# A change to a kernel

A Trainium2 kernel in raw Bass. Each change is traced through the code before it is run; then its result is given, and at the end why.

## The inputs

From the reference program:

~~~python
D_MODEL = 1024
BATCH = 1
SEQ = 1024
DEPTH = 2
DEC_BATCH = 8
DEC_SEQ = 1
PAST_LEN = 256
PAGE_SIZE = 128
N_EVEN = (DEPTH + 1) // 2
N_ODD = DEPTH // 2
MIX_WIDTH = D_MODEL
A_WIDTH = MIX_WIDTH // 2
A_GROUPS = 4
A_GROUP_DIM = A_WIDTH // A_GROUPS
A_CHUNK = 128
B_HEADS = 4
B_HEAD_DIM = (MIX_WIDTH // 2) // B_HEADS
B_WIDTH = B_HEADS * B_HEAD_DIM
B_CONV = 4
B_CHUNK = 64
C_HEADS = 8
C_HEAD_DIM = MIX_WIDTH // (2 * C_HEADS)
C_VDIM = 2 * C_HEAD_DIM
C_QBLOCK = 128
D_FF = ((8 * D_MODEL // 3 + 127) // 128) * 128
FFN_CONV = 3
EPS = 1e-6
EVEN_IN = 2 * A_WIDTH + 4 * B_WIDTH + 2 * B_HEADS
EVEN_SPLITS = [A_WIDTH, 2 * A_WIDTH, 2 * A_WIDTH + 3 * B_WIDTH, 2 * A_WIDTH + 4 * B_WIDTH, 2 * A_WIDTH + 4 * B_WIDTH + B_HEADS]
ODD_IN = 3 * MIX_WIDTH
kernel_name = "hybrid_gmlp_gdn_diffattn_step"
~~~

The reference program's inputs, by name, type and shape:

~~~text
x_prompt: float32 [1, 1024, 1024]
x_sample: float32 [8, 1, 1024]
cache_k: float32 [1, 20, 128, 8, 2, 64]
cache_v: float32 [1, 20, 128, 8, 128]
page_table: int32 [8, 2]
state_gdn: float32 [1, 8, 4, 128, 128]
state_gdn_conv: float32 [1, 8, 3, 1536]
state_ffn_conv: float32 [2, 8, 2, 2816]
norm_mix_pre: float32 [2, 1024]
norm_mix_post: float32 [2, 1024]
norm_ffn_pre: float32 [2, 1024]
norm_ffn_post: float32 [2, 1024]
w_in_even: float32 [1, 1024, 3080]
a_v_norm: float32 [1, 512]
a_w_s: float32 [1, 4, 128, 128]
a_b_s: float32 [1, 4, 128]
b_conv_w: float32 [1, 4, 1536]
b_a_log: float32 [1, 4]
b_dt_bias: float32 [1, 4]
b_out_norm: float32 [1, 128]
w_out_even: float32 [1, 1024, 1024]
w_in_odd: float32 [1, 1024, 3072]
c_lambda: float32 [1, 4, 64]
c_subln: float32 [1, 128]
w_out_odd: float32 [1, 1024, 1024]
w_ffn_gate: float32 [2, 1024, 2816]
w_ffn_up: float32 [2, 1024, 2816]
w_ffn_conv: float32 [2, 3, 2816]
b_ffn_conv: float32 [2, 2816]
w_ffn_down: float32 [2, 2816, 1024]
~~~

## The kernel

This version passes the check below. Parts that the changes do not touch are left out, as marked.

~~~python
import math
from contextlib import ExitStack
import numpy as np
import concourse.bass as bass
from concourse import mybir
ALU = mybir.AluOpType
ACT = mybir.ActivationFunctionType
F32 = mybir.dt.float32
F32R = mybir.dt.float32r
I32 = mybir.dt.int32
AX_X = mybir.AxisListType.X
P = 128
D = 1024
KD = D // P
PROMPT = 1024
SAMPLES = 8
# ... lines 17 to 23 left out
HEADS_C = 8
EPS = 1e-6
MASKED = -1e30
PAGES = 2
PAST = PAGES * P
# ... lines 29 to 52 left out
    dist = (np.arange(PROMPT) - (PROMPT - P))[None, :] - i[:, None]
# ... lines 54 to 56 left out
    head = (i // SAMPLES) % HEADS_C
# ... lines 58 to 63 left out
    def __init__(self, eng, sem, base=0):
        self.eng, self.sem, self.base, self.n = eng, sem, base, 0
# ... lines 66 to 89 left out
        self.squared, self.split, self.added = sem(name + "_squared"), sem(name + "_split"), sem(name + "_added")
        self.sq, self.sqh, self.sql, self.onesr, self.ps, self.r = sq, sqh, sql, onesr, ps, r
# ... lines 92 to 111 left out
    steps.done(act.activation(out, sums, ACT.Ln, scale=scale, bias=eps_col))
    return act.activation(out, out, ACT.Exp, scale=-0.5)
def stage_load_x(nc, T, x_prompt, x_sample, gains, consts):
    with ExitStack() as ctx:
        sb = lambda n, s, d=F32: ctx.enter_context(nc.sbuf_tensor("ld_" + n, s, d))
        sem = lambda n: nc.alloc_semaphore("ld_" + n)
        xin, xs, grow = sb("xin", [P, 2, D]), sb("xs", [SAMPLES, D]), sb("grow", [8, D])
        const_in, small_in, landed = sem("const_in"), sem("small_in"), [sem("landed0"), sem("landed1")]
        turned, moved = [sem("turned0"), sem("turned1")], [sem("moved0"), sem("moved1")]
        small_turned, prepared = sem("small_turned"), sem("prepared")
        src = x_prompt.rearrange("b (t p) d -> (b t) p d", p=P)
# ... lines 123 to 166 left out
def stage_norm(nc, T, name, post_row, pre_row, x_scratch, want_h=True):
    with ExitStack() as ctx:
        sb = lambda n, s, d=F32: ctx.enter_context(nc.sbuf_tensor(name + n, s, d))
        sem = lambda n: nc.alloc_semaphore(name + n)
# ... lines 171 to 245 left out
            def _(pool):
                for k in range(KD if want_h else 0):
                    pool.wait_ge(hi_done, k + 1)
                    pool.tensor_tensor(T.hl[:, k, :], sq[:, k % 2, :], T.hh[:, k, :], ALU.subtract).then_inc(lo_done, 1)
            @block.tensor
            def _(pe):
                if post:
                    for k in range(KD):
                        ss1.tensor(pe, k, k == 0, k == KD - 1)
                for k in range(KD if want_h else 0):
                    ss2.tensor(pe, k, k == 0, k == KD - 1)
def stage_project(nc, T, name, w, m_tiles, out_scratch=None, tail=None):
    BODY = 4
    n_iter = m_tiles // BODY
    with ExitStack() as ctx:
        sb = lambda n, s, d=F32: ctx.enter_context(nc.sbuf_tensor(name + n, s, d))
        sem = lambda n: nc.alloc_semaphore(name + n)
# ... lines 263 to 280 left out
                def load(i):
                    for b in range(2):
                        sp.wait_ge(lo[2 * b + 1], i)
                        sp.dma_start(raw[b], wk[:, :, bass.ds((2 * i + b) * 256, 256)]).then_inc(landed[b], 16)
                def store(j, i):
                    if out_scratch is not None:
                        sp.wait_ge(moved[j], i + 1)
                        sp.dma_start(rows[bass.ds(BODY * i + j, 1), :, :].rearrange("a p n -> p (a n)"),
                                     out[:, j % 2, :]).then_inc(stored[j], 16)
# ... lines 290 to 365 left out
def stage_ffn(nc, T, name, layer, w_gate, w_up, w_down, w_conv, b_conv, state, out_prompt, out_sample):
    ROWS = 2 * SAMPLES + 4
    with ExitStack() as ctx:
        sb = lambda n, s, d=F32: ctx.enter_context(nc.sbuf_tensor(name + n, s, d))
        sem = lambda n: nc.alloc_semaphore(name + n)
# ... lines 371 to 380 left out
        rows_in, turned, prm_done = sem("rows_in"), sem("turned"), sem("prm_done")
# ... lines 382 to 397 left out
            def _(sp):
                for b in range(SAMPLES):
                    sp.dma_start(rows[2 * b:2 * b + 2, :], state[layer, b]).then_inc(rows_in, 16)
                sp.dma_start(rows[2 * SAMPLES:2 * SAMPLES + 3, :], w_conv).then_inc(rows_in, 16)
                sp.dma_start(rows[2 * SAMPLES + 3:ROWS, :], b_conv).then_inc(rows_in, 16)
# ... lines 403 to 410 left out
            def _(dve):
                dve.memset(gate[:, 0:2], 0.0)
                dve.wait_ge(turned, 1)
                dve.tensor_copy(prm[:], T.ps[:, 6, 0:FT * ROWS].rearrange("p (t r) -> p t r", r=ROWS)).then_inc(prm_done, 1)
# ... lines 415 to 433 left out
                def split(s, g):
                    act.wait_ge(landed[s % 2], 16 * g + 16)
                    act.wait_ge(made[s], g)
                    act.activation(slot_h[s], raws[s % 2][:, :, P * (s // 2):P * (s // 2) + P],
                                   ACT.Copy).then_inc(hi[s], 1)
# ... lines 439 to 473 left out
                def split(s, g):
                    pool.wait_ge(hi[s], g + 1)
                    pool.tensor_tensor(slot_l[s], raws[s % 2][:, :, P * (s // 2):P * (s // 2) + P], slot_h[s],
                                              ALU.subtract).then_inc(lo[s], 1)
# ... lines 478 to 591 left out
            def _(pe):
                for t in range(FT):
                    ins = pe.transpose(flat[:, P * t:P * t + P], last[:, t, :], T.ident)
                ins.then_inc(keep_turned, 1)
            @block.vector
            def _(dve):
                dve.wait_ge(keep_turned, 1)
                dve.tensor_copy(kept_rows, flat[:, 0:FF]).then_inc(keep_moved, 1)
# ... lines 600 to 607 left out
    T = Trunk()
    sb = lambda n, s, d=F32: ctx.enter_context(nc.sbuf_tensor(n, s, d))
    T.ps = ctx.enter_context(nc.psum_tensor("ps", [P, 8, 512], F32))
    T.wraw, T.wh, T.wl = sb("wraw", [P, 6144]), sb("wh", [P, 6144], F32R), sb("wl", [P, 6144], F32R)
    T.con, T.onesr, T.eps = sb("con_sb", [P, 512]), sb("onesr", [P, P], F32R), sb("eps", [P, 1])
    T.ident = T.con[:, C_ID:C_ID + P]
    T.one = sb("one", [P, 1])
    T.gain = sb("gain", [P, KD, 8])
    T.acc = sb("acc", [P, KD, TOK])
# ... lines 617 to 619 left out
        self.ctx, self.nc, self.T, self.name = ExitStack(), nc, T, name
    def __enter__(self):
        self.T.hh = self.ctx.enter_context(self.nc.sbuf_tensor(self.name + "hi", [P, KD, TOK], F32R))
        self.T.hl = self.ctx.enter_context(self.nc.sbuf_tensor(self.name + "lo", [P, KD, TOK], F32R))
# ... lines 624 to 634 left out
            def _(act):
                for k in range(KD):
                    act.activation(T.hh[:, k, :], T.acc[:, k, :], ACT.Copy).then_inc(hi, 1)
            @block.vector
            def _(dve):
                for k in range(KD):
                    dve.wait_ge(hi, k + 1)
                    dve.tensor_tensor(T.hl[:, k, :], T.acc[:, k, :], T.hh[:, k, :], ALU.subtract).then_inc(lo, 1)
def stage_gmlp(nc, T, proj, v_gain, w_s, b_s, chunk_v):
    G = 4
    with ExitStack() as ctx:
        sb = lambda n, s, d=F32: ctx.enter_context(nc.sbuf_tensor("ga_" + n, s, d))
        sem = lambda n: nc.alloc_semaphore("ga_" + n)
        u, v, rstd = sb("u", [P, G, TOK]), sb("v", [P, G, TOK]), sb("rstd", [P, TOK])
        vt, mixed = sb("vt", [P, 2, G, P]), sb("mixed", [P, 2, G, P])
        wn, wt, bias = sb("wn", [P, G, P]), sb("wt", [P, G, P]), sb("bias", [P, G, P])
        w00, gain, incl = sb("w00", [P, G]), sb("gain", [P, G]), T.con[:, C_INCL:C_INCL + P]
        sm, cv = sb("sm", [P, G, SAMPLES]), sb("cv", [SAMPLES, G * P])
# ... lines 653 to 656 left out
        v_in, u_in, par_in, out_done = sem("v_in"), sem("u_in"), sem("par_in"), sem("out_done")
        v_act, u_act, rstd_done, act_own = sem("v_act"), sem("u_act"), sem("rstd_done"), sem("act_own")
        normed, w_turned, w_masked = sem("normed"), sem("w_turned"), sem("w_masked")
        turned, vt_moved, mixed_made, mix_moved = sem("turned"), sem("vt_moved"), sem("mixed_made"), sem("mix_moved")
# ... lines 661 to 754 left out
def head_norms(nc, T, name, tiles, scale, factor, after=None):
    n = len(tiles)
    with ExitStack() as ctx:
        sb = lambda s_, s, d=F32: ctx.enter_context(nc.sbuf_tensor(name + s_, s, d))
        sem = lambda s_: nc.alloc_semaphore(name + s_)
# ... lines 760 to 765 left out
        rooted, scaled, act_own = sem("rooted"), sem("scaled"), sem("act_own")
# ... lines 767 to 802 left out
def stage_conv_b(nc, T, proj, qkv, gates, w_conv, state, a_log, dt_bias, consts, out_prompt, out_sample):
    M = 3 * HEADS_B
    TAPS = 4
    ROWS = (TAPS - 1) * SAMPLES + TAPS
    KEEP = TAPS - 1 + SAMPLES
    W = M * P
    with ExitStack() as ctx:
        sb = lambda n, s, d=F32: ctx.enter_context(nc.sbuf_tensor("cb_" + n, s, d))
        sem = lambda n: nc.alloc_semaphore("cb_" + n)
# ... lines 812 to 819 left out
        rows_in, turned, prm_done, gates_in = sem("rows_in"), sem("turned"), sem("prm_done"), sem("gates_in")
# ... lines 821 to 824 left out
        mt = proj.rearrange("(m p) n -> m p n", p=P)
# ... lines 826 to 910 left out
            def _(act):
                with act.Fori(0, M // 2) as i:
                    for r in range(2):
                        act.wait_ge(conved, 2 * i + r + 1)
                        act.activation(one(qkv, 2 * i + r), conv[:, r, :], ACT.Silu).then_inc(silued, 1)
# ... lines 916 to 919 left out
            def _(pe):
                for t in range(M):
                    ins = pe.transpose(flat[:, P * t:P * t + P], last[:, t, :], T.ident)
                ins.then_inc(k_turned, 1)
            @block.vector
            def _(dve):
                dve.wait_ge(k_turned, 1)
                dve.tensor_copy(kept_rows, flat[:, 0:W]).then_inc(k_moved, 1)
# ... lines 928 to 934 left out
def stage_delta(nc, T, qkv, gates, consts, state_out):
    H = HEADS_B
    LV = 7
    with ExitStack() as ctx:
        sb = lambda n, s, d=F32: ctx.enter_context(nc.sbuf_tensor("gd_" + n, s, d))
        sem = lambda n: nc.alloc_semaphore("gd_" + n)
        masks, sel, cap = sb("masks", [P, LV, P]), sb("sel", [64, 8, P]), sb("cap", [P, P])
        tiles, rows = sb("tiles", [P, 3 * H, P]), sb("rows", [64, P])
# ... lines 943 to 946 left out
        bank = [T.ps[:, n, :].rearrange("p (h n) -> p h n", h=H) for n in range(8)]
# ... lines 948 to 952 left out
        staged, gates_spread, kv_turned, kk_made = sem("staged"), sem("gates_spread"), sem("kv_turned"), sem("kk_made")
# ... lines 954 to 960 left out
        o_made, o_moved, s_made, s_updated = sem("o_made"), sem("o_moved"), sem("s_made"), sem("s_updated")
# ... lines 962 to 964 left out
            def _(sp):
                sp.dma_start(masks[:], consts[:, C_LEVEL:C_LEVEL + LV * P].rearrange("p (l n) -> p l n", l=LV)
                             ).then_inc(con_in, 16)
                sp.dma_start(sel[:], consts[0:64, C_SEL:C_SEL + 8 * P].rearrange("p (l n) -> p l n", l=8)
                             ).then_inc(con_in, 16)
            @block.vector
            def _(dve):
                dve.memset(state[:], 0.0)
                dve.tensor_scalar(cap[:], T.con[:, C_INCL:C_INCL + P], -MASKED, MASKED, ALU.mult, ALU.add
                                  ).then_inc(cap_done, 1)
                dve.wait_ge(con_in, 32)
        with nc.Block() as block:
# ... lines 977 to 1035 left out
            def _(dve):
                with dve.Fori(0, NCHUNK) as c:
                    steps = Steps(dve, dve_own, 1 * c)
                    dve.wait_ge(s_made, c)
                    cols = bass.ds(P * c, P)
# ... lines 1041 to 1116 left out
            def _(sp):
                sp.wait_ge(s_updated, H * NCHUNK)
                sp.dma_start(state_out.rearrange("h d e -> d h e"), state[:]).then_inc(out_done, 16)
                sp.wait_ge(out_done, 16)
def stage_delta_sample(nc, T, qkv, gates, consts, state_in, state_out):
    H, B = HEADS_B, SAMPLES
    J = H * B
    with ExitStack() as ctx:
        sb = lambda n, s, d=F32: ctx.enter_context(nc.sbuf_tensor("gs_" + n, s, d))
        sem = lambda n: nc.alloc_semaphore("gs_" + n)
        sel, st, kq = sb("sel", [64, 8, P]), sb("st", [P, J, P]), sb("kq", [P, J, 2])
        beta, a, qk, prod, u, o, vs, srows = (sb(n, [P, J]) for n in "beta a qk prod u o vs srows".split())
        kt, ut = sb("kt", [J, P]), sb("ut", [J, P])
# ... lines 1130 to 1132 left out
        turned, ud_done, outer, st_new, out_done = sem("turned"), sem("ud_done"), sem("outer"), sem("st_new"), sem("out_done")
        with nc.Block() as block:
# ... lines 1135 to 1166 left out
            def _(act):
                act.wait_ge(spread, 1)
                act.activation(a[:], T.ps[:, 1, J:2 * J], ACT.Exp).then_inc(a_done, 1)
            @block.vector
            def _(dve):
# ... lines 1172 to 1193 left out
                dve.tensor_copy(kt[:], T.ps[0:J, 3, 0:P]).then_inc(ud_done, 1)
                steps.done(dve.tensor_copy(ut[:], T.ps[0:J, 3, P:2 * P]))
                dve.tensor_tensor(ud, over(ut[:], J), per_column(T.ident[0:J, 0:J], P), ALU.mult).then_inc(ud_done, 1)
                for half in range(2):
                    for n in range(16):
                        j = 16 * half + n
                        dve.wait_ge(outer, 4 * half + n // 4 + 1)
                        dve.scalar_tensor_tensor(out=st[:, j, :], in0=st[:, j, :], scalar=a[:, j:j + 1],
                                                 in1=T.ps[:, 4 + n // 4, P * (n % 4):P * (n % 4) + P],
                                                 op0=ALU.mult, op1=ALU.add).then_inc(st_new, 1)
def stage_gate_z(nc, T, proj, g_out):
    H = HEADS_B
    with ExitStack() as ctx:
# ... lines 1207 to 1211 left out
            def _(sp):
                sp.dma_start(z[:], proj.rearrange("(m p) n -> p m n", p=P)[:, 20:24, :]).then_inc(z_in, 16)
                sp.dma_start(gain[:], g_out.rearrange("(a b) -> a b", b=1)).then_inc(z_in, 16)
            @block.scalar
            def _(act):
                act.wait_ge(z_in, 32)
                act.activation(z[:], z[:], ACT.Silu).then_inc(zs, 1)
        head_norms(nc, T, "gz", [T.acc[:, H + h, :] for h in range(H)], 1.0 / P, lambda k: gain[:], lambda k: z[:, k, :])
# ... lines 1220 to 1232 left out
def stage_lambda(nc, T, nlam, subln_cols, subln_rows, c_lambda, c_subln):
    with ExitStack() as ctx:
        sem = lambda n: nc.alloc_semaphore("lm_" + n)
        lq = ctx.enter_context(nc.sbuf_tensor("lm_lq", [P, 4, 64], F32))
        pr = ctx.enter_context(nc.sbuf_tensor("lm_pr", [P, 2, 64], F32))
        sm = ctx.enter_context(nc.sbuf_tensor("lm_sm", [P, 2], F32))
        par_in, own, exped = sem("par_in"), sem("own"), sem("exped")
        with nc.Block() as block:
            @block.sync
            def _(sp):
                sp.dma_start(lq[:], c_lambda.rearrange("a d -> (a d)").partition_broadcast(P)).then_inc(par_in, 16)
                sp.dma_start(subln_rows, c_subln.partition_broadcast(P)).then_inc(par_in, 16)
                sp.dma_start(subln_cols, c_subln.rearrange("(a b) -> a b", b=1)).then_inc(par_in, 16)
            @block.vector
            def _(dve):
                steps = Steps(dve, own)
                dve.wait_ge(par_in, 48)
                steps.note(dve.tensor_scalar(subln_rows, subln_rows, 1.0 - LAM_INIT, None, ALU.mult))
                steps.note(dve.tensor_scalar(subln_cols, subln_cols, 1.0 - LAM_INIT, None, ALU.mult))
                steps.done(dve.tensor_tensor(pr[:], lq[:, 0:4:2, :], lq[:, 1:4:2, :], ALU.mult))
                steps.note(dve.tensor_reduce(sm[:], pr[:], AX_X, ALU.add))
                dve.wait_ge(exped, 1)
                dve.scalar_tensor_tensor(out=nlam, in0=sm[:, 1:2], scalar=-LAM_INIT, in1=sm[:, 0:1], op0=ALU.add,
                                         op1=ALU.subtract)
            @block.scalar
            def _(act):
                act.wait_ge(own, 4)
                act.activation(sm[:], sm[:], ACT.Exp).then_inc(exped, 1)
def stage_attention(nc, T, proj, consts, nlam, subln_rows, k_out, v_out):
# ... lines 1262 to 1286 stand in the diff
        w_turned, wt_moved, av_made, o_moved, squared = (sem(n) for n in "w_turned wt_moved av_made o_moved squared".split())
        logged, rooted, normed = sem("logged"), sem("rooted"), sem("normed")
        mt = proj.rearrange("(m p) n -> m p n", p=P)
# ... lines 1290 to 1295 stand in the diff
            def _(sp):
                sp.dma_start(dist[:], consts[:, C_DIST:C_DIST + PROMPT]).then_inc(con_in, 16)
                sp.dma_start(slope[:], consts[:, C_SLOPE:C_SLOPE + H]).then_inc(con_in, 16)
                sp.dma_start(half[:], consts[:, C_HALF:C_HALF + 2]).then_inc(con_in, 16)
            @block.vector
            def _(dve):
                dve.wait_ge(con_in, 48)
                dve.tensor_scalar(half[:], half[:], 64.0 ** -0.5, None, ALU.mult).then_inc(half_done, 1)
        with nc.Block() as block:
            @block.sync
            def _(sp):
# ... lines 1307 to 1468 stand in the diff
    N_POOL = cache_k.shape[0]
    with ExitStack() as ctx:
        sb = lambda n, s, d=F32: ctx.enter_context(nc.sbuf_tensor("as_" + n, s, d))
        sem = lambda n: nc.alloc_semaphore("as_" + n)
        xs = sb("xs", [P, 3 * H, B])
        xrows, qrow, qm = sb("xrows", [B, 3 * D]), sb("qrow", [B, D]), sb("qm", [B, D])
        table = sb("table", [1, B * PAGES], I32)
        page, prod, qb = sb("page", [P, PAGES, D]), sb("prod", [P, PAGES, D]), sb("qb", [P, D])
        sc, scp = sb("sc", [P, PAGES, B, 2 * H]), sb("scp", [P, PAGES, P])
        sbias, half, pair = sb("sbias", [P, PAST + 1]), sb("half", [P, 2]), sb("pair", [P, J])
        s, pn, pq = sb("s", [P, PAST + 1]), sb("pn", [P, 2, J]), sb("pq", [P, J])
        mx, sm, wcol = sb("mx", [P, 2]), sb("sm", [P, 2]), sb("wcol", [P, P])
        wk, wb, av, sq, rs = sb("wk", [P, PAGES, J]), sb("wb", [P, PAGES, H]), sb("av", [P, H, B]), sb("sq", [P, J]), sb("rs", [P, J])
        x_in, con_in, r_turned, r_moved, out_done = (sem(n) for n in "x_in con_in r_turned r_moved out_done".split())
        qm_done, qb_made, qb_moved, page_in, multiplied, reduced = (sem(n) for n in "qm_done qb_made qb_moved page_in multiplied reduced".split())
        own, t_made, s_moved, exped, p_turned, wc_done, wn_made = (sem(n) for n in "own t_made s_moved exped p_turned wc_done wn_made".split())
        v_in, wb_done, o_made, o_moved, own2, ss_made, rooted, act_own = (sem(n) for n in "v_in wb_done o_made o_moved own2 ss_made rooted act_own".split())
        ptab = sem("ptab")
        def load_page(sp, cache, dst, i, signal):
            for j in range(PAGES):
                n = sp.value_load(table[0:1, bass.ds(PAGES * i + j, 1)], min_val=0, max_val=N_POOL - 1)
                sp.dma_start(dst[:, j, :], cache[bass.ds(n, 1), :, :].rearrange("a p n -> p (a n)")).then_inc(signal, 16)
        with nc.Block() as block:
            @block.sync
            def _(sp):
# ... lines 1494 to 1496 left out
                sp.dma_start(half[:], consts[:, C_HALF:C_HALF + 2]).then_inc(con_in, 16)
# ... lines 1498 to 1504 left out
            def _(pe):
                pe.wait_ge(x_in, 16)
                flat = T.ps[0:B, 0:6, :].rearrange("r b n -> r (b n)")
                for m in range(3 * H):
                    ins = pe.transpose(flat[:, P * m:P * m + P], xs[:, m, :], T.ident)
# ... lines 1510 to 1517 left out
        with nc.Block() as block:
            @block.sync
            def _(sp):
                with sp.Fori(0, B) as b:
                    sp.wait_ge(multiplied, PAGES * b)
                    load_page(sp, cache_k, page, b, page_in)
            @block.vector
            def _(dve):
                with dve.Fori(0, B) as b:
                    dve.wait_ge(qb_made, b)
                    dve.tensor_scalar(qm[:], qrow[:], T.ident[0:B, bass.ds(b, 1)], None, ALU.mult).then_inc(qm_done, 1)
                    for j in range(PAGES):
                        dve.wait_ge(multiplied, PAGES * b + j + 1)
                        dve.tensor_reduce(sc[:, j, bass.ds(b, 1), :].rearrange("p a m -> p (a m)"),
                                          prod[:, j, :].rearrange("p (m d) -> p m d", d=64), AX_X, ALU.add
# ... lines 1533 to 1543 left out
            def _(act):
                with act.Fori(0, B) as b:
                    act.wait_ge(qb_made, b + 1)
                    act.wait_ge(multiplied, PAGES * b)
                    act.activation(qb[:], T.ps[:, 0:2, :].rearrange("p a n -> p (a n)"), ACT.Copy).then_inc(qb_moved, 1)
# ... lines 1549 to 1582 left out
            def _(act):
                act.wait_ge(s_moved, 1)
                act.activation(s[:], s[:], ACT.Exp, bias=mx[:, 1:2], accum_out=sm[:, 0:1]).then_inc(exped, 1)
# ... lines 1586 to 1599 left out
            def _(sp):
                with sp.Fori(0, B) as b:
                    sp.wait_ge(o_made, b)
                    load_page(sp, cache_v, page, b, v_in)
# ... lines 1604 to 1636 left out
            def _(pe):
                pe.wait_ge(own2, 3)
                pe.matmul(T.ps[:, 4, 0:J], T.con[:, C_ONE:C_ONE + P], sq[:], start=True, stop=True).then_inc(ss_made, 1)
            @block.scalar
            def _(act):
                steps = Steps(act, act_own)
                act.wait_ge(ss_made, 1)
                rsqrt_of(act, steps, rs[:], T.ps[:, 4, 0:J], 1.0 / P, T.eps[:]).then_inc(rooted, 1)
def mixer_odd(nc, T, proj, ins, outs, consts):
    with ExitStack() as ctx:
        nlam = ctx.enter_context(nc.sbuf_tensor("nlam", [P, 1], F32))
        cols = ctx.enter_context(nc.sbuf_tensor("subln_cols", [P, 1], F32))
        rows = ctx.enter_context(nc.sbuf_tensor("subln_rows", [P, P], F32))
# ... lines 1650 to 1657 left out
def stage_output(nc, T, y_prompt, y_sample):
    with ExitStack() as ctx:
        sb = lambda n, s, d=F32: ctx.enter_context(nc.sbuf_tensor("out_" + n, s, d))
        sem = lambda n: nc.alloc_semaphore("out_" + n)
        y, ys = sb("y", [P, 2, D]), sb("ys", [SAMPLES, D])
        turned, moved, stored, s_stored = sem("turned"), sem("moved"), [sem("stored0"), sem("stored1")], sem("s_stored")
        dst = y_prompt.rearrange("b (t p) d -> (b t) p d", p=P)
# ... lines 1665 to 1703 left out
        T = open_trunk(nc, ctx)
# ... lines 1705 to 1746 left out
    arrays, ins, outs = {}, {}, {}
# ... lines 1748 to 1750 left out
        ins[name] = nc.dram_tensor(f"in_{name}", a.shape, mybir.dt.from_np(a.dtype), kind="ExternalInput").ap()
# ... lines 1752 to 1758 left out
~~~

## The check

Each version is built for the chip and then run in the instruction-level simulator with its race detector on. The run must end, and the outputs must be finite and agree with the reference within bounds. A version can fail by a data race, a semaphore race, a deadlock, NaN or inf, wrong values, a read of memory that it has not written, or a refusal by the build. The simulator fills memory that was never written with NaN and refuses most reads of bytes that still belong to an earlier tile.

## Change 1, to the kernel above

~~~diff
--- before.py
+++ after.py
@@ -1262,25 +1262,41 @@
     H, NQ = HEADS_C, NCHUNK
     spans = [(i + 1) * P for i in range(NQ)]
     parts = [1 if s <= 512 else 2 for s in spans]
+    LEAD = 4
+    def ahead(h, p, i, d, more):
+        n = i + d
+        if n < 0 or (n >= NQ and not more):
+            return None
+        return (h, p, n) if n < NQ else (h + 1, 1 - p, n - NQ)
+    def run_heads(eng, start, head):
+        start()
+        with eng.Fori(0, H // 2 - 1) as j:
+            head(2 * j, 0, True)
+            head(2 * j + 1, 1, True)
+        head(H - 2, 0, True)
+        head(H - 1, 1, False)
     with ExitStack() as ctx:
         sb = lambda n, s, d=F32: ctx.enter_context(nc.sbuf_tensor("at_" + n, s, d))
         sem = lambda n: nc.alloc_semaphore("at_" + n)
         qin, kin, vin = (sb(n, [P, PROMPT]) for n in ("qin", "kin", "vin"))
-        kh, kl = (T.wh[:, n * PROMPT:(n + 1) * PROMPT] for n in range(2))
-        qh = [T.wh[:, (2 + c) * PROMPT:(3 + c) * PROMPT] for c in range(2)]
-        ql = [T.wl[:, c * PROMPT:(c + 1) * PROMPT] for c in range(2)]
-        vt, kt = sb("vt", [P, NQ, P]), sb("kt", [P, NQ, P])
-        dist, bias = sb("dist", [P, PROMPT]), sb("bias", [P, PROMPT])
+        split = lambda p, n: (T.wh, T.wl)[p][:, n * PROMPT:(n + 1) * PROMPT]
+        kh, kl = [split(p, 0) for p in range(2)], [split(p, 1) for p in range(2)]
+        qh = [[split(p, 2 + c) for c in range(2)] for p in range(2)]
+        ql = [[split(p, 4 + c) for c in range(2)] for p in range(2)]
+        vt, kt = sb("vt", [P, 2, NQ, P]), sb("kt", [P, NQ, P])
+        dist = sb("dist", [P, PROMPT])
+        bias = T.wraw[:, 0:2 * PROMPT].rearrange("p (r n) -> p r n", r=2)
+        w = T.wraw[:, 2 * PROMPT:4 * PROMPT].rearrange("p (r n) -> p r n", r=2)
+        wt = T.wraw[:, 4 * PROMPT:6 * PROMPT].rearrange("p (r t e) -> p r t e", r=2, e=P)
         slope, half = sb("slope", [P, H]), sb("half", [P, 2])
-        s = T.wraw[:, 0:4 * PROMPT].rearrange("p (r c n) -> p r c n", r=2, c=2)
-        w, wt = sb("w", [P, 2, PROMPT]), sb("wt", [P, 2, NQ, P])
-        o, junk = sb("o", [P, NQ, P]), sb("junk", [P, P])
-        mx, nmx, sm, rc = (sb(n, [P, 2, 2]) for n in ("mx", "nmx", "sm", "rc"))
-        ms = sb("ms", [P, NQ])
+        s = sb("s", [P, 4, 2, PROMPT])
+        o, junk = sb("o", [P, 2, NQ, P]), sb("junk", [P, P])
+        mx, nmx, sm, rc = (sb(n, [P, 4, 2]) for n in ("mx", "nmx", "sm", "rc"))
+        ms = sb("ms", [P, 2, NQ])
         con_in, half_done, seen = sem("con_in"), sem("half_done"), sem("seen")
         q_in, k_in, v_in = sem("q_in"), sem("k_in"), sem("v_in")
         q_hi, q_lo, k_hi, k_lo, bias_done = sem("q_hi"), sem("q_lo"), sem("k_hi"), sem("k_lo"), sem("bias_done")
-        turned, taken = sem("turned"), sem("taken")
+        kv_turned, kv_taken, o_turned, o_taken = sem("kv_turned"), sem("kv_taken"), sem("o_turned"), sem("o_taken")
         v_stored, k_stored = sem("v_stored"), sem("k_stored")
         scored, maxed, negated, exped = sem("scored"), sem("maxed"), sem("negated"), sem("exped")
         inverted, coefs, w_first, weighted = sem("inverted"), sem("coefs"), sem("w_first"), sem("weighted")
@@ -1290,6 +1306,7 @@
         k_rows = k_out.rearrange("(t p) (h e) -> h p t e", p=P, e=P)
         v_rows = v_out.rearrange("(t p) (h e) -> h p t e", p=P, e=P)
         scores = lambda c, i: T.ps[:, 2 * c:2 * c + parts[i], 0:spans[i] // parts[i]]
+        av = lambda i: T.ps[:, 6, P * (i % 2):P * (i % 2) + P]
         fold = lambda ap, i: ap[:, 0:spans[i]].rearrange("p (a n) -> p a n", a=parts[i])
         with nc.Block() as block:
             @block.sync
@@ -1307,162 +1324,264 @@
                 def load(h):
                     sp.wait_ge(q_lo, 2 * h)
                     sp.dma_start(qin[:], mt[bass.ds(h, 1), :, 0:PROMPT].rearrange("a p n -> p (a n)")).then_inc(q_in, 16)
-                    sp.wait_ge(turned, 6 * h)
+                    sp.wait_ge(kv_turned, 4 * h)
                     sp.wait_ge(k_lo, h)
+                    sp.dma_start(kin[:], mt[bass.ds(h + H, 1), :, 0:PROMPT].rearrange("a p n -> p (a n)")).then_inc(k_in, 16)
                     sp.dma_start(vin[:], mt[bass.ds(h + 2 * H, 1), :, 0:PROMPT].rearrange("a p n -> p (a n)")).then_inc(v_in, 16)
-                    sp.dma_start(kin[:], mt[bass.ds(h + H, 1), :, 0:PROMPT].rearrange("a p n -> p (a n)")).then_inc(k_in, 16)
-                def store(h):
-                    sp.wait_ge(taken, 6 * h + 2)
-                    sp.dma_start(v_rows[bass.ds(h, 1), :, :, :].rearrange("a p t e -> p (a t) e"), vt[:]).then_inc(v_stored, 16)
-                    sp.wait_ge(taken, 6 * h + 4)
+                def store(h, p):
+                    sp.wait_ge(kv_taken, 4 * h + 2)
+                    sp.dma_start(v_rows[bass.ds(h, 1), :, :, :].rearrange("a p t e -> p (a t) e"), vt[:, p]).then_inc(v_stored, 16)
+                    sp.wait_ge(kv_taken, 4 * h + 4)
                     sp.dma_start(k_rows[bass.ds(h, 1), :, :, :].rearrange("a p t e -> p (a t) e"), kt[:]).then_inc(k_stored, 16)
-                load(0)
-                with sp.Fori(0, H - 1) as h:
-                    store(h)
-                    load(h + 1)
-                store(H - 1)
+                def head(h, p, more):
+                    store(h, p)
+                    if more:
+                        load(h + 1)
+                run_heads(sp, lambda: load(0), head)
                 sp.wait_ge(v_stored, 16 * H)
                 sp.wait_ge(k_stored, 16 * H)
             @block.tensor
             def _(pe):
-                with pe.Fori(0, H) as h:
-                    def turn(n, tiles):
-                        pe.wait_ge(taken, 6 * h + n)
-                        for j, x in enumerate(tiles):
-                            ins = pe.transpose(T.ps[:, 7, P * j:P * j + P], x, T.ident)
-                        ins.then_inc(turned, 1)
-                    def score(i):
-                        if i >= 1:
-                            pe.wait_ge(maxed, 2 * NQ * h + 2 * i)
-                        width = spans[i] // parts[i]
-                        for c in range(2):
-                            for part in range(parts[i]):
-                                cols = slice(part * width, (part + 1) * width)
-                                for n, (a, b) in enumerate(((qh[c], kh), (qh[c], kl), (ql[c], kh))):
-                                    ins = pe.matmul(T.ps[:, 2 * c + part, 0:width], a[:, P * i:P * i + P], b[:, cols],
-                                                    start=n == 0, stop=n == 2)
-                            ins.then_inc(scored, 1)
-                    pe.wait_ge(v_in, 16 * h + 16)
-                    pe.wait_ge(k_in, 16 * h + 16)
+                def turn_kv(h, n, outputs_before):
+                    pe.wait_ge((v_in, v_in, k_in, k_in)[n], 16 * h + 16)
+                    pe.wait_ge(kv_taken, 4 * h + n)
+                    if outputs_before is not None:
+                        pe.wait_ge(o_taken, outputs_before)
+                    src = (vin, kin)[n // 2]
+                    for j in range(4):
+                        t = 4 * (n % 2) + j
+                        ins = pe.transpose(T.ps[:, 7, P * j:P * j + P], src[:, P * t:P * t + P], T.ident)
+                    ins.then_inc(kv_turned, 1)
+                def turn_output(h, p, n, kv_before):
+                    pe.wait_ge(normed, NQ * h + 4 * n + 4)
+                    pe.wait_ge(o_taken, 2 * h + n)
+                    pe.wait_ge(kv_taken, kv_before)
+                    for j in range(4):
+                        ins = pe.transpose(T.ps[:, 7, P * j:P * j + P], o[:, p, 4 * n + j, :], T.ident)
+                    ins.then_inc(o_turned, 1)
+                def score(h, p, i):
+                    if i == 0:
+                        pe.wait_ge(q_lo, 2 * h + 2)
+                        pe.wait_ge(k_lo, h + 1)
+                    pe.wait_ge(maxed, 2 * NQ * h + 2 * i)
+                    width = spans[i] // parts[i]
+                    for c in range(2):
+                        for part in range(parts[i]):
+                            cols = slice(part * width, (part + 1) * width)
+                            for n, (a, b) in enumerate(((qh[p][c], kh[p]), (qh[p][c], kl[p]), (ql[p][c], kh[p]))):
+                                ins = pe.matmul(T.ps[:, 2 * c + part, 0:width], a[:, P * i:P * i + P], b[:, cols],
+                                                start=n == 0, stop=n == 2)
+                        ins.then_inc(scored, 1)
+                def turn_weights(h, p, i):
+                    pe.wait_ge(weighted, NQ * h + i + 1)
+                    pe.wait_ge(wt_moved, NQ * h + i)
+                    for t in range(i + 1):
+                        ins = pe.transpose(T.ps[:, 4 + t // 4, P * (t % 4):P * (t % 4) + P],
+                                           w[:, i % 2, P * t:P * t + P], T.ident)
+                    ins.then_inc(w_turned, 1)
+                def times_values(h, p, i):
+                    pe.wait_ge(wt_moved, NQ * h + i + 1)
+                    pe.wait_ge(o_moved, NQ * h + i)
+                    pe.wait_ge(squared, NQ * h + i)
+                    if i == 0:
+                        pe.wait_ge(kv_taken, 4 * h + 2)
+                    for t in range(i + 1):
+                        ins = pe.matmul(av(i), wt[:, i % 2, t, :], vt[:, p, t, :], start=t == 0, stop=t == i)
+                    ins.then_inc(av_made, 1)
+                def step(h, p, i, more):
+                    if i >= 0:
+                        times_values(h, p, i)
+                    for f, d in ((turn_weights, 1), (score, LEAD)):
+                        tile = ahead(h, p, i, d, more)
+                        if tile is not None:
+                            f(*tile)
+                def head(h, p, more):
+                    for i in range(NQ):
+                        step(h, p, i, more)
+                        n = {0: 0, 1: 1, 4: 2, 5: 3}.get(i)
+                        if more and n is not None:
+                            turn_kv(h + 1, n, 2 * h if p == 0 or n >= 2 else 2 * (h - 1))
+                        if p == 1 and i in (2, 3):
+                            turn_output(h - 1, 0, i - 2, 4 * (h + 1) + (2 if more else 0))
+                    if p == 1:
+                        for n in range(2):
+                            turn_output(h, 1, n, 4 * (h + 1) + (4 if more else 0))
+                def start():
                     for n in range(4):
-                        src = (vin, kin)[n // 2]
-                        turn(n, [src[:, P * t:P * t + P] for t in range(4 * (n % 2), 4 * (n % 2) + 4)])
-                    pe.wait_ge(q_lo, 2 * h + 2)
-                    pe.wait_ge(k_lo, h + 1)
-                    pe.wait_ge(maxed, 2 * NQ * h)
-                    score(0)
-                    for i in range(NQ):
-                        if i + 1 < NQ:
-                            score(i + 1)
-                        pe.wait_ge(weighted, NQ * h + i + 1)
-                        pe.wait_ge(wt_moved, NQ * h + i)
-                        for t in range(i + 1):
-                            ins = pe.transpose(T.ps[:, 4 + t // 4, P * (t % 4):P * (t % 4) + P],
-                                               w[:, i % 2, P * t:P * t + P], T.ident)
-                        ins.then_inc(w_turned, 1)
-                        pe.wait_ge(wt_moved, NQ * h + i + 1)
-                        pe.wait_ge(o_moved, NQ * h + i)
-                        for t in range(i + 1):
-                            ins = pe.matmul(T.ps[:, 6, 0:P], wt[:, i % 2, t, :], vt[:, t, :], start=t == 0, stop=t == i)
-                        ins.then_inc(av_made, 1)
-                    for n in range(2):
-                        pe.wait_ge(normed, NQ * h + NQ)
-                        turn(4 + n, [o[:, t, :] for t in range(4 * n, 4 * n + 4)])
+                        turn_kv(0, n, None)
+                    for i in range(-LEAD, 0):
+                        step(0, 0, i, True)
+                run_heads(pe, start, head)
             @block.scalar
             def _(act):
-                with act.Fori(0, H) as h:
+                def split_q(h, p):
                     act.wait_ge(q_in, 16 * h + 16)
-                    act.wait_ge(scored, 2 * NQ * h)
                     for c in range(2):
-                        act.activation(qh[c], qin[:], ACT.Copy, scale=half[:, c:c + 1]).then_inc(q_hi, 1)
+                        act.activation(qh[p][c], qin[:], ACT.Copy, scale=half[:, c:c + 1]).then_inc(q_hi, 1)
+                def split_k(h, p):
                     act.wait_ge(k_in, 16 * h + 16)
-                    act.activation(kh, kin[:], ACT.Copy).then_inc(k_hi, 1)
-                    act.wait_ge(maxed, 2 * NQ * h)
-                    act.activation(bias[:], dist[:], ACT.Copy, scale=slope[:, bass.ds(h, 1)]).then_inc(bias_done, 1)
-                    act.wait_ge(v_stored, 16 * h)
-                    act.wait_ge(k_stored, 16 * h)
+                    act.activation(kh[p], kin[:], ACT.Copy).then_inc(k_hi, 1)
+                def make_bias(h, p):
+                    act.activation(bias[:, p, :], dist[:], ACT.Copy, scale=slope[:, bass.ds(h, 1)]).then_inc(bias_done, 1)
+                def take_kv(h, p, n):
+                    act.wait_ge(kv_turned, 4 * h + n + 1)
+                    dst = (vt[:, p], kt)[n // 2]
+                    act.activation(dst[:, 4 * (n % 2):4 * (n % 2) + 4, :], T.ps[:, 7, :].rearrange("p (t e) -> p t e", t=4),
+                                   ACT.Copy).then_inc(kv_taken, 1)
+                def exponentials(h, p, i):
+                    act.wait_ge(negated, NQ * h + i + 1)
+                    for c in range(2):
+                        x = s[:, i % 4, c, 0:spans[i]]
+                        act.activation(x, x, ACT.Exp, bias=nmx[:, i % 4, c:c + 1],
+                                       accum_out=sm[:, i % 4, c:c + 1]).then_inc(exped, 1)
+                def square(h, p, i):
+                    act.wait_ge(av_made, NQ * h + i + 1)
+                    act.wait_ge(squared, NQ * h + i)
+                    if i == 0:
+                        act.wait_ge(normed, NQ * h if p == 0 else NQ * (h - 1))
+                    act.activation(junk[:], av(i), ACT.Square, accum_out=ms[:, p, i:i + 1]).then_inc(squared, 1)
+                def take_weights(h, p, i):
+                    act.wait_ge(w_turned, NQ * h + i + 1)
+                    act.wait_ge(av_made, NQ * h + i)
+                    for b in range(i // 4 + 1):
+                        n = min(4, i + 1 - 4 * b)
+                        ins = act.activation(wt[:, i % 2, 4 * b:4 * b + n, :],
+                                             T.ps[:, 4 + b, 0:P * n].rearrange("p (t e) -> p t e", t=n), ACT.Copy)
+                    ins.then_inc(wt_moved, 1)
+                def step(h, p, i, more):
+                    tile = ahead(h, p, i, 2, more)
+                    if tile is not None:
+                        exponentials(*tile)
+                    if i >= 0:
+                        square(h, p, i)
+                    tile = ahead(h, p, i, 1, more)
+                    if tile is not None:
+                        take_weights(*tile)
+                def root(h, p):
+                    act.wait_ge(squared, NQ * h + NQ)
+                    act.activation(ms[:, p, :], ms[:, p, :], ACT.Ln, scale=1.0 / P, bias=T.eps[:]).then_inc(logged, 1)
+                    act.wait_ge(logged, h + 1)
+                    act.activation(ms[:, p, :], ms[:, p, :], ACT.Exp, scale=-0.5).then_inc(rooted, 1)
+                def take_output(h, n):
+                    act.wait_ge(o_turned, 2 * h + n + 1)
+                    act.activation(T.acc[:, bass.ds(h, 1), 512 * n:512 * n + 512].rearrange("p a n -> p (a n)"),
+                                   T.ps[:, 7, :], ACT.Copy).then_inc(o_taken, 1)
+                def head(h, p, more):
+                    for i in range(NQ):
+                        step(h, p, i, more)
+                        if more and i == 0:
+                            act.wait_ge(v_stored, 16 * h)
+                            act.wait_ge(scored, 2 * NQ * h)
+                            split_q(h + 1, 1 - p)
+                        if p == 1 and i == 0:
+                            root(h - 1, 0)
+                        if more and i == 1:
+                            split_k(h + 1, 1 - p)
+                        if more and i == 2:
+                            act.wait_ge(maxed, 2 * NQ * h)
+                            make_bias(h + 1, 1 - p)
+                        n = {0: 0, 1: 1, 4: 2, 5: 3}.get(i)
+                        if more and n is not None:
+                            if n == 2:
+                                act.wait_ge(k_stored, 16 * h + 16)
+                            take_kv(h + 1, 1 - p, n)
+                        if p == 1 and i in (2, 3):
+                            take_output(h - 1, i - 2)
+                    if p == 1:
+                        root(h, 1)
+                        for n in range(2):
+                            take_output(h, n)
+                def start():
+                    split_q(0, 0)
+                    split_k(0, 0)
+                    make_bias(0, 0)
                     for n in range(4):
-                        act.wait_ge(turned, 6 * h + n + 1)
-                        act.activation((vt, kt)[n // 2][:, 4 * (n % 2):4 * (n % 2) + 4, :],
-                                       T.ps[:, 7, :].rearrange("p (t e) -> p t e", t=4), ACT.Copy).then_inc(taken, 1)
-                    def exponentials(i):
-                        act.wait_ge(negated, NQ * h + i + 1)
-                        for c in range(2):
-                            x = s[:, i % 2, c, 0:spans[i]]
-                            act.activation(x, x, ACT.Exp, bias=nmx[:, i % 2, c:c + 1],
-                                           accum_out=sm[:, i % 2, c:c + 1]).then_inc(exped, 1)
-                    exponentials(0)
-                    for i in range(NQ):
-                        if i + 1 < NQ:
-                            exponentials(i + 1)
-                        act.wait_ge(w_turned, NQ * h + i + 1)
-                        for b in range(i // 4 + 1):
-                            n = min(4, i + 1 - 4 * b)
-                            ins = act.activation(wt[:, i % 2, 4 * b:4 * b + n, :],
-                                                 T.ps[:, 4 + b, 0:P * n].rearrange("p (t e) -> p t e", t=n), ACT.Copy)
-                        ins.then_inc(wt_moved, 1)
-                        act.wait_ge(av_made, NQ * h + i + 1)
-                        act.wait_ge(o_moved, NQ * h + i + 1)
-                        act.wait_ge(squared, NQ * h + i)
-                        act.activation(junk[:], o[:, i, :], ACT.Square, accum_out=ms[:, i:i + 1]).then_inc(squared, 1)
-                    act.wait_ge(squared, NQ * h + NQ)
-                    act.activation(ms[:], ms[:], ACT.Ln, scale=1.0 / P, bias=T.eps[:]).then_inc(logged, 1)
-                    act.wait_ge(logged, h + 1)
-                    act.activation(ms[:], ms[:], ACT.Exp, scale=-0.5).then_inc(rooted, 1)
-                    for n in range(2):
-                        act.wait_ge(turned, 6 * h + 5 + n)
-                        act.activation(T.acc[:, bass.ds(h, 1), 512 * n:512 * n + 512].rearrange("p a n -> p (a n)"),
-                                       T.ps[:, 7, :], ACT.Copy).then_inc(taken, 1)
-            @block.vector
-            def _(dve):
-                with dve.Fori(0, H) as h:
+                        take_kv(0, 0, n)
+                    for i in range(-LEAD, 0):
+                        step(0, 0, i, True)
+                run_heads(act, start, head)
+            @block.vector
+            def _(dve):
+                def split_q(h, p):
                     for c in range(2):
                         dve.wait_ge(q_hi, 2 * h + c + 1)
-                        dve.scalar_tensor_tensor(out=ql[c], in0=qin[:], scalar=half[:, c:c + 1], in1=qh[c],
+                        dve.scalar_tensor_tensor(out=ql[p][c], in0=qin[:], scalar=half[:, c:c + 1], in1=qh[p][c],
                                                  op0=ALU.mult, op1=ALU.subtract).then_inc(q_lo, 1)
-                    def maxima(i):
-                        if i == 0:
-                            dve.wait_ge(bias_done, h + 1)
-                        for c in range(2):
-                            dve.wait_ge(scored, 2 * NQ * h + 2 * i + c + 1)
-                            dve.sem_inc(seen, 1)
-                            dve.tensor_tensor_reduce(fold(s[:, i % 2, c, :], i), scores(c, i), fold(bias[:, PROMPT - spans[i]:], i), 1.0,
-                                                     -3e38, ALU.add, ALU.max, mx[:, i % 2, c:c + 1]).then_inc(maxed, 1)
-                        dve.wait_ge(maxed, 2 * NQ * h + 2 * i + 2)
-                        dve.tensor_scalar(nmx[:, i % 2, :], mx[:, i % 2, :], -1.0, None, ALU.mult).then_inc(negated, 1)
-                    maxima(0)
-                    for i in range(NQ):
-                        dve.wait_ge(exped, 2 * NQ * h + 2 * i + 2)
-                        dve.reciprocal(rc[:, i % 2, :], sm[:, i % 2, :]).then_inc(inverted, 1)
-                        dve.wait_ge(inverted, NQ * h + i + 1)
-                        dve.tensor_scalar(rc[:, i % 2, 1:2], rc[:, i % 2, 1:2], nlam, None, ALU.mult).then_inc(coefs, 1)
-                        if i + 1 < NQ:
-                            maxima(i + 1)
-                        dve.wait_ge(w_first, NQ * h + i + 1)
-                        dve.wait_ge(coefs, NQ * h + i + 1)
-                        x = w[:, i % 2, 0:spans[i]]
-                        dve.scalar_tensor_tensor(out=x, in0=s[:, i % 2, 1, 0:spans[i]], scalar=rc[:, i % 2, 1:2], in1=x,
-                                                 op0=ALU.mult, op1=ALU.add).then_inc(weighted, 1)
-                        dve.wait_ge(av_made, NQ * h + i + 1)
-                        dve.tensor_copy(o[:, i, :], T.ps[:, 6, 0:P]).then_inc(o_moved, 1)
+                def weigh(h, p, i):
+                    dve.wait_ge(w_first, NQ * h + i + 1)
+                    x = w[:, i % 2, 0:spans[i]]
+                    dve.scalar_tensor_tensor(out=x, in0=s[:, i % 4, 1, 0:spans[i]], scalar=rc[:, i % 4, 1:2], in1=x,
+                                             op0=ALU.mult, op1=ALU.add).then_inc(weighted, 1)
+                def maxima(h, p, i):
+                    if i == 0:
+                        dve.wait_ge(bias_done, h + 1)
+                    for c in range(2):
+                        dve.wait_ge(scored, 2 * NQ * h + 2 * i + c + 1)
+                        dve.sem_inc(seen, 1)
+                        dve.tensor_tensor_reduce(fold(s[:, i % 4, c, :], i), scores(c, i),
+                                                 fold(bias[:, p, PROMPT - spans[i]:], i), 1.0,
+                                                 -3e38, ALU.add, ALU.max, mx[:, i % 4, c:c + 1]).then_inc(maxed, 1)
+                    dve.wait_ge(maxed, 2 * NQ * h + 2 * i + 2)
+                    dve.tensor_scalar(nmx[:, i % 4, :], mx[:, i % 4, :], -1.0, None, ALU.mult).then_inc(negated, 1)
+                def coefficients(h, p, i):
+                    dve.wait_ge(exped, 2 * NQ * h + 2 * i + 2)
+                    dve.reciprocal(rc[:, i % 4, :], sm[:, i % 4, :]).then_inc(inverted, 1)
+                    dve.wait_ge(inverted, NQ * h + i + 1)
+                    dve.tensor_scalar(rc[:, i % 4, 1:2], rc[:, i % 4, 1:2], nlam, None, ALU.mult).then_inc(coefs, 1)
+                def take_output(h, p, i):
+                    dve.wait_ge(av_made, NQ * h + i + 1)
+                    if i == 0:
+                        dve.wait_ge(o_turned, 2 * h if p == 0 else 2 * (h - 1))
+                    dve.tensor_copy(o[:, p, i, :], av(i)).then_inc(o_moved, 1)
+                def norm(h, p):
                     dve.wait_ge(rooted, h + 1)
                     dve.wait_ge(o_moved, NQ * h + NQ)
                     for i in range(NQ):
-                        dve.scalar_tensor_tensor(out=o[:, i, :], in0=o[:, i, :], scalar=ms[:, i:i + 1], in1=subln_rows,
-                                                 op0=ALU.mult, op1=ALU.mult).then_inc(normed, 1)
+                        dve.scalar_tensor_tensor(out=o[:, p, i, :], in0=o[:, p, i, :], scalar=ms[:, p, i:i + 1],
+                                                 in1=subln_rows, op0=ALU.mult, op1=ALU.mult).then_inc(normed, 1)
+                def step(h, p, i, more):
+                    for f, d in ((weigh, 1), (maxima, 3), (coefficients, 2)):
+                        tile = ahead(h, p, i, d, more)
+                        if tile is not None:
+                            f(*tile)
+                    if i >= 0:
+                        take_output(h, p, i)
+                def head(h, p, more):
+                    for i in range(NQ):
+                        step(h, p, i, more)
+                        if more and i == 1:
+                            split_q(h + 1, 1 - p)
+                        if p == 1 and i == 1:
+                            norm(h - 1, 0)
+                    if p == 1:
+                        norm(h, 1)
+                def start():
+                    split_q(0, 0)
+                    for i in range(-LEAD, 0):
+                        step(0, 0, i, True)
+                run_heads(dve, start, head)
             @block.gpsimd
             def _(pool):
-                with pool.Fori(0, H) as h:
+                def split_k(h, p):
                     pool.wait_ge(k_hi, h + 1)
-                    pool.tensor_tensor(kl, kin[:], kh, ALU.subtract).then_inc(k_lo, 1)
+                    pool.tensor_tensor(kl[p], kin[:], kh[p], ALU.subtract).then_inc(k_lo, 1)
+                def first(h, p, i):
+                    pool.wait_ge(coefs, NQ * h + i + 1)
+                    pool.wait_ge(w_turned, NQ * h + (i - 1 if i else 0))
+                    pool.tensor_tensor(w[:, i % 2, 0:spans[i]], s[:, i % 4, 0, 0:spans[i]],
+                                       rc[:, i % 4, 0:1].to_broadcast([P, spans[i]]), ALU.mult).then_inc(w_first, 1)
+                def head(h, p, more):
                     for i in range(NQ):
-                        pool.wait_ge(coefs, NQ * h + i + 1)
-                        if i >= 2:
-                            pool.wait_ge(w_turned, NQ * h + i - 1)
-                        else:
-                            pool.wait_ge(w_turned, NQ * h)
-                        pool.tensor_tensor(w[:, i % 2, 0:spans[i]], s[:, i % 2, 0, 0:spans[i]],
-                                           rc[:, i % 2, 0:1].to_broadcast([P, spans[i]]), ALU.mult).then_inc(w_first, 1)
+                        tile = ahead(h, p, i, 2, more)
+                        if tile is not None:
+                            first(*tile)
+                        if more and i == 2:
+                            split_k(h + 1, 1 - p)
+                def start():
+                    split_k(0, 0)
+                    for i in range(2):
+                        first(0, 0, i)
+                run_heads(pool, start, head)
 def stage_attention_sample(nc, T, proj, consts, nlam, subln_cols, cache_k, cache_v, page_table, k_out, v_out):
     H, B = HEADS_C, SAMPLES
     J = H * B
~~~

### Trace

1. Hunks in order.
 - Setup: `LEAD = 4`, `ahead`, `run_heads`. `kh/kl/qh/ql` get two parities in `T.wh`/`T.wl`. `vt`, `o`, `ms` get two parities. `s`, `mx`, `nmx`, `sm`, `rc` get four slots. `bias`, `w`, `wt` move into `T.wraw`.
 - Semaphores: `turned`/`taken` split into `kv_*` and `o_*`. `v_stored` and `k_stored` stay single.
 - `av(i)`: two 128-column slices of PSUM bank 6.
 - SP: load and store order, `vt[:, p]`.
 - PE: scores in banks 0-3 four tiles ahead, weights in 4-5, values in 6, K/V and output turns in 7.
 - ACT: splits, copies, exponentials; `square` now reads `av(i)`.
 - DVE: `weigh`, `maxima`, `coefficients`, `take_output`, `norm`. Pool: `split_k`, `first`.

2. Shapes and space. `T.wraw` has 6144 columns; `bias`, `w` and `wt` take 2048 each, which fills it exactly. `split(p, 5)` ends at column 6144. `wh` and `wl` are F32R, as the split operands were before. The `at_` tiles grow by about 20 KiB, mostly from `s` at 32 KiB; the total over all live tiles cannot be formed from the printed lines.

3. Does the start deadlock? PE runs `turn_kv(0, 0..3)`, scores 0, 1, 2, then `turn_weights(0)` and score 3. DVE at i=-3 does maxima(0); at -2 maxima(1), coefficients(0); at -1 weigh(0), maxima(2), coefficients(1). ACT at -2 does exponentials(0), at -1 exponentials(1) and take_weights(0). Pool starts first(0) after `coefs` 1. PE's `weighted` 1 is met by weigh(0), whose inputs come from earlier issues. Score 3 waits `maxed` 6, met by maxima(2). The cycle does not close.

4. First trip, head 1, i=2. PE does times_values(2) after `wt_moved` 11, turn_weights(3) after `weighted` 12, score(6) after `maxed` 28, then `turn_output(0, 0, 0, 10)`. ACT at i=2 issues exponentials(4) before `take_output(0, 0)`, so DVE's coefficients(4) is not held by that output wait. DVE's `norm(0, 0)` at i=1 needs `rooted` 1, which ACT produced at i=0 through `root(0, 0)`. The turn is therefore fed.

5. Head boundary and last trip. At i=7 of an odd head, DVE finishes take_output(7), then `norm(h, 1)`; ACT runs `root(h, 1)` before waiting `o_turned`. The next even head's `square` waits `normed` 8h, already reachable. For h=7, `more` is False and `ahead` returns None past tile 7; `turn_output(7, 1, n, 32)` has 32 K/V takes. No hang appears.

6. Are four `s` slots enough? At step i maxima(i+3) writes the slot of tile i-1. weigh(i-1) ran at an earlier DVE step after `w_first`, so Pool had finished; its exponentials were covered by `exped` in coefficients. `weigh` lost its `coefs` wait, but `first` waits `coefs` and increments `w_first`, which carries the order of `rc`.

7. `w` slots: first(i) waits `w_turned` at 8h+i-1, meaning tile i-2 is turned. For i=0 it waits 8h, covering tile 7 of the previous head; i=1 has the same value. `wt`: take_weights(i) waits `av_made` 8h+i, which covers slot i-2.

8. Split operands. ACT overwrites `qh[1-p]` after `scored` 16h, so all scores of head h-1 are done; `kh` follows on the same engine. `bias[1-p]` waits `maxed` 16h. These close.

9. Bank 7. K/V and output turns cross-wait: `turn_kv` takes `outputs_before`, `turn_output` takes `kv_before`. In head 1, i=2, the value 10 covers n=0,1; at i=4, `o_taken` 2 covers both outputs of head 0. Only ACT reads this bank.

10. Bank 6. PE waits `o_moved` and `squared` at 8h+i, so the previous reads are finished before it writes. But do the two readers overlap each other? `square` waits `av_made`, and `take_output` waits the same `av_made`; the former `act.wait_ge(o_moved, ...)` is gone. Nothing orders ACT's read and DVE's read of one bank, all quadrants. The Trainium skill's PSUM page says such read pairs raise a collision on the chip and can return wrong data. Whether the race detector counts two reads is not printed. The suspicion stays open.

11. `v_stored`. Before, ACT waited `v_stored` 16h before filling the only `vt`, so one V store could be in flight. Now `vt` has two slots. In head 0 at i=0 the wait is `v_stored` >= 0, after which `take_kv(1, 1, 0)` and, at i=1, `take_kv(1, 1, 1)` bring `kv_taken` to 6. SP's `store(1, 1)` waits only `kv_taken` 6 and issues the V store of head 1. Has V store 0 completed by then? The loads of head 1 wait `q_lo`, `kv_turned`, `k_lo`; none waits `v_stored`.

12. Does `k_stored` help? ACT waits `k_stored` 16 at i=4, later than `kv_taken` 6, and that concerns a different DMA. So V stores 0 and 1 can both be adding to `v_stored`.

13. In head 1 at i=0 ACT waits `v_stored` >= 16 to refill `vt[:, 0]` for head 2. Sixteen may be, say, 10 engine increments from store 0 and 6 from store 1. The Trainium skill's DMA page says completion is not FIFO per issuing engine and that two DMAs in flight sharing one semaphore make such a wait pass early. Store 0 may still be reading `vt[:, 0]` when ACT writes it. The same holds for each later head. The final `v_stored` 128 is the total and is unambiguous.

14. Other DMA semaphores: `q_in` is bounded by `q_lo`, `v_in` by `kv_turned` and `k_in` by `k_lo`, one in flight each. `k_stored` at 16h+16 precedes the next K copy, so it has one in flight.

15. Weighing. The schedule's slot and bank waits hold, and the arithmetic is unchanged. Two suspicions stand: the shared `v_stored` wait, which increments of two stores may meet, and the unordered ACT/DVE reads of bank 6. The latter occurs earlier but depends on the detector treating two reads as a conflict. The former, if real, breaks semaphore ordering irrespective of data, so a semaphore race is the likelier failure.

Verdict before the run: it fails with a semaphore race (chance of passing: 27 in 100).

### Result

The version failed with a data race.

~~~text
PsumBankConflict: PSUM bank conflict (core 0): DVE READ(ps) and the earlier Activation READ(ps) both use PSUM bank 6, partitions 0-31, and nothing orders them: the earlier instruction is Activation instruction #528 and engine DVE is only synchronized with Activation instructions through #527.
Prior Instruction I-7040 : ACT Activation wait:S[at_normed]>=R[Activation_tmp_7028] out=[dt.float32@at_junk_set:[[128, 128], [1, 128]], dt.float32@at_ms_set:[[16, 128], [1, 1]]] in=[dt.float32@ps_set+3072:[[4096, 128], [1, 128]], 0, 1, 0] func=ActivationFunctionType.Square  update:S[at_squared]++1
Current Instruction I-7615 : DVE TensorCopy wait:S[at_o_turned]>=R[DVE_tmp_7612] out=[dt.float32@at_o_set:[[2048, 128], [1, 128]]] in=[dt.float32@ps_set+3072:[[4096, 128], [1, 128]]]  update:S[at_o_moved]++1
~~~

## Trying a fix

Step 10 found it: I-7040 is `square`, I-7615 `take_output`, both reading bank 6, with DVE synchronized only through Activation #527. `square` must again wait for `o_moved`, supplying that order. Steps 11 to 13 suspect a second fault; an SP wait would serialize the stores sharing `v_stored`.

~~~diff
--- before.py
+++ after.py
@@ -1330,4 +1330,5 @@
                     sp.dma_start(vin[:], mt[bass.ds(h + 2 * H, 1), :, 0:PROMPT].rearrange("a p n -> p (a n)")).then_inc(v_in, 16)
                 def store(h, p):
+                    sp.wait_ge(v_stored, 16 * h)
                     sp.wait_ge(kv_taken, 4 * h + 2)
                     sp.dma_start(v_rows[bass.ds(h, 1), :, :, :].rearrange("a p t e -> p (a t) e"), vt[:, p]).then_inc(v_stored, 16)
@@ -1440,4 +1441,5 @@
                     if i == 0:
                         act.wait_ge(normed, NQ * h if p == 0 else NQ * (h - 1))
+                    act.wait_ge(o_moved, NQ * h + i + 1)
                     act.activation(junk[:], av(i), ACT.Square, accum_out=ms[:, p, i:i + 1]).then_inc(squared, 1)
                 def take_weights(h, p, i):
~~~

DVE's read of bank 6 now ends before ACT's starts, and PE still waits for both. The new risk is a cycle: `take_output(i)` follows `coefficients(i+2)`, but ACT issues `exponentials(i+2)` before `square(i)`, so none closes. With the SP wait, increments of V store h follow the 16h that ACT counts. Neither wait adds a tile. Remaining risk lies in later heads, which the failed run may not have reached. Chance of passing: 86 in 100.

The patched version passed the check.

The pass shows that the two waits together satisfy the check; it tests neither hunk alone, and the patched version was not run on a chip. The `square` wait cures the bank 6 fault, giving up that read's independence of DVE's copy. The cause's "a second fault" is not shown by any run: ACT's earlier `k_stored` wait likely means that V store h has finished reading `vt` before ACT refills it. The order of the increments is another matter. Where a wait counts increments of a DMA that its engine does not yet know complete, an increment that it does not count must be ordered after the wait or after the increments that it counts. Without the SP wait, V store h's increments do not follow ACT's wait for 16h, but they likely follow the increments which that wait counts: SP waits `kv_taken` 4h+2, which follows `v_in` 16h+16, and SP issued that V load after V store h-1. The SP wait likely only repeats that order.

## Why change 1 failed

The deciding rule, on the Trainium skill's PSUM page, is that two engines may not use one bank and quadrant at the same time, read against read included; column slices cannot help. Before the change `square` read `o` in SBUF, after `o_moved`, so DVE was the bank's only reader.

A chip can be harmed: that page measured overlapping ScalarE and VectorE reads raising the error on 20 of 20 executes, mostly with wrong data. The failing version itself was not run on a chip.

The trace in hindsight. Step 10 found the fault and then left it open with "Whether the race detector counts two reads is not printed." Step 15 ranked it second on that doubt, so the verdict named the wrong failure, a semaphore race. The PSUM page counts reads against reads, so the pair was a firm fault before the run, not an open suspicion.

Steps 11 and 12 say that V stores 0 and 1 can both be adding to `v_stored`, and step 13 concludes that store 0 may still be reading `vt[:, 0]`; both are likely false. V store 1 waits `kv_taken` 6, which follows `v_in` 32, and SP issued that V load after V store 0. Before head 1 refills `vt[:, 0]`, ACT has waited `k_stored` 16 at `i == 4` of head 0, and SP issued that K store after V store 0. The two have the same shape, so likely the same engines. By the DMA page each engine's strongly ordered increment lands after that engine's earlier writes, so V store 0's own increments had likely landed too, and the later `v_stored` 16 is already met by store 0. Step 12 dismissed this wait as concerning "a different DMA". That clears the data; the order of the increments likely comes from `v_in` 32 behind `kv_taken` 6, without the added SP wait.

To carry over. When a change lets a second engine use a PSUM bank and quadrant, as ACT does here beside DVE, check that a wait orders the two accesses, since two reads conflict too. For a DMA semaphore that two transfers share, check that each increment which a wait does not count is ordered after that wait or after the increments that it counts. Before saying that the data is at risk as well, check whether a later DMA of the same queue, on the same engines, has already been waited for.
